# A change to a kernel

A Trainium2 kernel in Tile. Each change is traced through the code before it is run; then its result is given, and at the end why.

## The inputs

From the reference program:

~~~python
D_MODEL = 1024
BATCH = 1
SEQ = 512
DEPTH = 1
DEC_BATCH = 1
DEC_SEQ = 32
PAST_LEN = 128
CHUNK = 64
PLE_DIM = 256
M_HEADS = 4
M_INNER = 2 * D_MODEL
M_HD = M_INNER // M_HEADS
CONV_W = 4
H_EXPAND = 128
H_WIDTH = D_MODEL
H_HEADS = H_WIDTH // H_EXPAND
IN_SIZES = (M_INNER, M_INNER, M_INNER, M_HEADS, M_HEADS, H_WIDTH, H_WIDTH, H_WIDTH, H_WIDTH, D_MODEL, D_MODEL)
N_IN = 3 * M_INNER + 2 * M_HEADS + 4 * H_WIDTH + 2 * D_MODEL
EPS = 1e-6
kernel_name = 'mlstm_hgrn2_gated_stream_step'
_drawn_inputs = setup_inputs
def setup_inputs(seed: int = 0) -> dict:
    key = jax.random.key(seed)
    ks = jax.random.split(key, 32)
    nrm = lambda k, s, sc: jax.random.normal(k, s, jnp.float32) * sc
    return {
        'x_prompt': nrm(ks[0], (BATCH, SEQ, D_MODEL), 1.0),
        'x_sample': nrm(ks[1], (DEC_BATCH, DEC_SEQ, D_MODEL), 1.0),
        'state_conv': nrm(ks[2], (DEPTH, DEC_BATCH, CONV_W - 1, M_INNER), 1.0),
        'state_mlstm_C': nrm(ks[3], (DEPTH, DEC_BATCH, M_HEADS, M_HD, M_HD), 0.05),
        'state_mlstm_n': nrm(ks[4], (DEPTH, DEC_BATCH, M_HEADS, M_HD), 0.05),
        'state_mlstm_m': nrm(ks[5], (DEPTH, DEC_BATCH, M_HEADS), 1.0),
        'state_hgrn': nrm(ks[6], (DEPTH, DEC_BATCH, H_HEADS, H_EXPAND, H_EXPAND), 0.1),
        'p_prompt': nrm(ks[7], (DEPTH, BATCH, SEQ, PLE_DIM), 1.0),
        'p_sample': nrm(ks[8], (DEPTH, DEC_BATCH, DEC_SEQ, PLE_DIM), 1.0),
        'norm_g': 1.0 + nrm(ks[9], (DEPTH, D_MODEL), 0.1),
        'w_in': nrm(ks[10], (DEPTH, D_MODEL, N_IN), D_MODEL ** -0.5),
        'b_ig': nrm(ks[11], (DEPTH, M_HEADS), 0.1),
        'b_fg': jnp.linspace(3.0, 6.0, M_HEADS)[None, :] + nrm(ks[12], (DEPTH, M_HEADS), 0.1),
        'conv_w': nrm(ks[13], (DEPTH, CONV_W, M_INNER), CONV_W ** -0.5),
        'conv_b': nrm(ks[14], (DEPTH, M_INNER), 0.02),
        'w_qm': nrm(ks[15], (DEPTH, M_HEADS, M_HD, M_HD), M_HD ** -0.5),
        'w_km': nrm(ks[16], (DEPTH, M_HEADS, M_HD, M_HD), M_HD ** -0.5),
        'mnorm_g': 1.0 + nrm(ks[17], (DEPTH, M_INNER), 0.1),
        'm_skip': 1.0 + nrm(ks[18], (DEPTH, M_INNER), 0.1),
        'w_brm': nrm(ks[19], (DEPTH, M_INNER, D_MODEL), M_INNER ** -0.5),
        'hgrn_lb': nrm(ks[20], (DEPTH + 1, H_WIDTH), 0.1),
        'hnorm_g': 1.0 + nrm(ks[21], (DEPTH, H_WIDTH), 0.1),
        'w_brh': nrm(ks[22], (DEPTH, H_WIDTH, D_MODEL), H_WIDTH ** -0.5),
        'w_out': nrm(ks[23], (DEPTH, D_MODEL, D_MODEL), D_MODEL ** -0.5),
        'w_ple': nrm(ks[24], (DEPTH, PLE_DIM, D_MODEL), PLE_DIM ** -0.5),
        'w_pg': nrm(ks[25], (DEPTH, D_MODEL, D_MODEL), D_MODEL ** -0.5),
        'final_g': 1.0 + nrm(ks[26], (D_MODEL,), 0.1),
    }
def setup_inputs(seed=0):
    import zlib
    import numpy as np
    out = dict(_drawn_inputs(seed))
    spreads = {}
    factors = {'state_hgrn': 8.0, 'm_skip': 3.442}
    for name, (base, spread) in spreads.items():
        noise = np.random.default_rng([zlib.crc32(name.encode()), seed]).standard_normal(out[name].shape)
        drawn = base * np.exp(spread * noise) if base else spread * noise
        out[name] = __import__('jax').numpy.asarray(drawn.astype(out[name].dtype))
    for name, factor in factors.items():
        out[name] = (out[name] * factor).astype(out[name].dtype)
    return out
~~~

## The kernel

This version passes the check below. Parts that the changes do not touch are left out, as marked.

~~~python
from contextlib import ExitStack
import numpy as np
import concourse.bass as bass
import concourse.tile as tile
from concourse import mybir
from concourse._compat import with_exitstack
F32 = mybir.dt.float32
F32R = mybir.dt.float32r
I32 = mybir.dt.int32
U8 = mybir.dt.uint8
AF = mybir.ActivationFunctionType
ALU = mybir.AluOpType
P = 128
D = 1024
KD = D // P
NS = 32
NP = 512
T = NS + NP
TH = T // 2
MH = 4
HD = 512
KH = HD // P
HH = 8
NB = NP // P
VW = HD + 4
VH = VW // 2
EPS = 1e-6
NEG = -1e30
HB = NP // 2 + NS
LEVELS = (1, 2, 4, 8, 16, 32, 64)
SLOT = 550
NSLOT = 27
NEVAC = 17
NRAWBUF = 3
NRAW = 3
V_NG, V_FG, V_CW, V_CB, V_MG, V_SK, V_LB, V_HG, V_CS = 0, 8, 16, 80, 96, 112, 128, 144, 152
NV = 200
@with_exitstack
def hybrid_step(ctx: ExitStack, tc: tile.TileContext, a, o):
    nc = tc.nc
    V, S, G, PE = nc.vector, nc.scalar, nc.gpsimd, nc.tensor
    cp = ctx.enter_context(tc.tile_pool(name="cp", bufs=1))
    wp = ctx.enter_context(tc.tile_pool(name="wp", bufs=3))
    sp = ctx.enter_context(tc.tile_pool(name="sp", bufs=NSLOT))
    tp = ctx.enter_context(tc.tile_pool(name="tp", bufs=2))
    pd = ctx.enter_context(tc.tile_pool(name="pd", bufs=2, space=bass.MemoryType.PSUM))
    pa = ctx.enter_context(tc.tile_pool(name="pa", bufs=2, space=bass.MemoryType.PSUM))
    dr = ctx.enter_context(tc.tile_pool(name="dr", bufs=1, space=bass.MemoryType.DRAM))
    def slot(name, dt=F32):
        return sp.tile([P, SLOT], dt, tag="s", name=name)
    def eslot(name, dt=F32):
        return sp.tile([P, SLOT], dt, tag="e", name=name, bufs=NEVAC)
    def small(name, shape, dt=F32, bufs=2):
        return tp.tile(shape, dt, tag=name, name=name, bufs=bufs)
    def two(ap):
        return ap.rearrange("p (a b) -> p a b", a=2)
    def pdense(name):
        return pd.tile([P, 2, 512], F32, tag="d", name=name)
    def paux(name):
        return pa.tile([P, 2, 512], F32, tag="a", name=name)
    def split(src, name):
        hi, lo = slot(name + "h", F32R), slot(name + "l", F32R)
        S.copy(hi[:, :T], src)
        V.tensor_tensor(lo[:, :T], src, hi[:, :T].bitcast(F32), ALU.subtract)
        return hi, lo
    def weight(src, name, cols=1024):
        raw = wp.tile([P, 1024], F32, tag="wr", name=name + "r", bufs=NRAWBUF)
        nc.sync.dma_start(raw[:, :cols], src)
        hi = wp.tile([P, 1024], F32R, tag="wh", name=name + "h")
        lo = wp.tile([P, 1024], F32R, tag="wl", name=name + "l")
        S.copy(hi[:, :cols], raw[:, :cols])
        V.tensor_tensor(lo[:, :cols], raw[:, :cols], hi[:, :cols].bitcast(F32), ALU.subtract)
        return hi, lo
    def dense(w, off, step, m, xs, name, cut=TH, ps=None):
        ps = pdense(name) if ps is None else ps
        n = len(xs)
        halves = (slice(0, cut), slice(cut, T))
        for k, (xh, xl) in enumerate(xs):
            for j, (ww, xx) in enumerate(((w[0], xh), (w[0], xl), (w[1], xh))):
                for b, c in enumerate(halves):
                    PE.matmul(
                        ps[:m, b, : c.stop - c.start],
                        ww[:, off + k * step : off + k * step + m],
                        xx[:, c],
                        start=(k == 0 and j == 0),
                        stop=(k == n - 1 and j == 2),
                    )
        return ps[:m, :, :TH] if cut == TH else ps
    def rsqrt(y, v, p, n, iters=3):
        t = small("rsq_t", [P, 8], I32)
        u = small("rsq_u", [P, 8])
        V.tensor_scalar(t[:p, :n], v.bitcast(I32), 1, None, ALU.logical_shift_right)
        V.tensor_scalar(y.bitcast(I32), t[:p, :n], -1, 0x5F3759DF, ALU.mult, ALU.add)
        for _ in range(iters):
            V.tensor_tensor(u[:p, :n], y, y, ALU.mult)
            V.scalar_tensor_tensor(u[:p, :n], u[:p, :n], -0.5, v, ALU.mult, ALU.mult)
            V.scalar_tensor_tensor(y, u[:p, :n], 1.5, y, ALU.add, ALU.mult)
    vec = cp.tile([P, NV], F32, name="vec")
    nc.sync.dma_start(vec, a["vec"])
    xt, wu = [], []
    WQ = 512
    def part(f, q):
        while len(wu) <= f:
            wu.append(tuple(wp.tile([P, 1024], d, tag="w" + n, name=f"wu{len(wu)}{n}", bufs=3) for n, d in (("r", F32), ("h", F32R), ("l", F32R))))
        nc.sync.dma_start(wu[f][0][:, q * WQ : (q + 1) * WQ], a["w_in"][f, :, q * WQ : (q + 1) * WQ])
    def part_split(f, q):
        raw, hi, lo = (t[:, q * WQ : (q + 1) * WQ] for t in wu[f])
        S.copy(hi, raw)
        V.tensor_tensor(lo, raw, hi.bitcast(F32), ALU.subtract)
# ... lines 110 to 116 left out
    ident = cp.tile([P, P], F32, name="ident")
    nc.scalar.dma_start(ident, a["ident"])
    gv = cp.tile([MH, 3], F32, name="gv")
    nc.scalar.dma_start(gv, a["gv"])
    ones = cp.tile([P, 2], F32, name="ones")
    G.memset(ones, 1.0)
    zero4 = cp.tile([P, 4], F32, name="zero4")
    G.memset(zero4, 0.0)
    one4 = cp.tile([P, 4], F32, name="one4")
    G.memset(one4, 0.0)
    G.memset(one4[:, 0:1], 1.0)
    def vcol(i):
        return vec[:, i : i + 1]
    def rms_cols(acc, blocks, name):
        pc = paux(name + "pc")
        n = len(blocks)
        st = small("rms_s", [P, 8])
# ... lines 134 to 147 left out
    def bcast(out, r, i, m):
        PE.matmul(out, r[:m, i : i + 1].to_broadcast([m, P]), ident[:m, :m], start=True, stop=True)
# ... lines 150 to 183 left out
    bcast(pb[:, 1, 0:NS], r, 0, NS)
    rb = slot("rb")
    S.copy(rb[:, NS:T], pb[:, 0, :])
    S.copy(rb[:, :NS], pb[:, 1, :NS])
    uacc = []
    for f in range(len(wu)):
        ps = pdense(f"u{f}") if f < 2 else paux(f"u{f}")
        uacc.append(dense(wu[f][1:], 0, P, P, x0, f"u{f}", ps=ps))
    uin = [conv_in(f, acc, True) for f, acc in enumerate(uacc)]
    xs = []
    for k in range(KD):
        t = xt[k]
        V.scalar_tensor_tensor(t[:, :T], t[:, :T], vcol(V_NG + k), rb[:, :T], ALU.mult, ALU.mult)
        xh = cp.tile([P, T], F32R, name=f"xh{k}")
        xl = cp.tile([P, T], F32R, name=f"xl{k}")
        S.copy(xh, t[:, :T])
        G.tensor_tensor(xl, t[:, :T], xh.bitcast(F32), ALU.subtract)
        xs.append((xh, xl))
    uo = cp.tile([P, 16, 2, 3], F32, name="uo")
    ya = [cp.tile([P, T], F32, name=f"ya{f}") for f in range(KD)]
    st8 = [dict() for _ in range(MH)]
    def pick(out, op, base, chan, step, keep, fill):
        G.memset(out, keep)
        G.affine_select(
            out=out, in_=out, compare_op=op, fill=fill, base=base, pattern=[[step, P]], channel_multiplier=chan
        )
    cmask = cp.tile([P, P], F32, name="cmask")
    pick(cmask, ALU.is_ge, 0, -1, 1, 0.0, NEG)
    anti = cp.tile([P, P], F32, name="anti")
    pick(anti, ALU.not_equal, 1 - P, 1, 1, 0.0, 1.0)
    tri = cp.tile([P, 2, P], F32, name="tri")
    pick(tri[:, 0, :], ALU.is_gt, 0, 1, -1, 1.0, 0.0)
    pick(tri[:, 1, :], ALU.is_gt, 0, -1, 1, 1.0, 0.0)
    sxt = cp.tile([P, P], F32, name="sxt")
    nc.gpsimd.dma_start(sxt, a["sxt"])
    lmask = cp.tile([P, len(LEVELS), HB], U8, name="lmask")
    for i, c in enumerate(LEVELS):
        V.tensor_scalar(
            lmask[:, i, : 2 * P].rearrange("p (b t) -> p b t", b=2),
            sxt.rearrange("p (o t) -> p o t", o=1).to_broadcast([P, 2, P]),
            float(c),
            None,
            ALU.is_ge,
        )
        V.tensor_scalar(lmask[:, i, 2 * P :], sxt[:, :NS], float(c), None, ALU.is_ge)
    def stage_u(h):
        cc, cs = [], []
        for f in range(KH):
            ft = h * KH + f
            if ft < len(uin):
                ub = uin[ft]
            else:
                raw = ft < NRAW
                w = weight(a["w_in"][ft], f"wu{ft}")
                ub = conv_in(ft, dense(w, 0, P, P, x0 if raw else xs, f"u{ft}"), raw)
            G.tensor_copy(uo[:, ft, 0, :], ub[:, 547:550])
            G.tensor_copy(uo[:, ft, 1, :], ub[:, 32:35])
            cv = slot(f"cv{ft}")
            V.tensor_scalar(cv[:, :547], ub[:, :547], vcol(V_CW + 4 * ft), vcol(V_CB + ft), ALU.mult, ALU.add)
            for j in range(1, 4):
                V.scalar_tensor_tensor(
                    cv[:, :547], ub[:, j : j + 547], vcol(V_CW + 4 * ft + j), cv[:, :547], ALU.mult, ALU.add
                )
            c = slot(f"c{ft}")
# ... lines 248 to 251 left out
        st8[h].update(cc=cc, cs=cs)
    def stage_gates():
        wg = weight(a["w_gate"], "wg", cols=KD * 36)
        gp = dense(wg, 0, 36, 36, xs, "gates")
        def row(name, w=T):
            return cp.tile([MH, w], F32, name=name)
# ... lines 258 to 266 left out
        S.activation(e, e, AF.Ln, bias=1.0)
# ... lines 268 to 279 left out
        for b in range(1, NB):
            V.tensor_copy(d0[:, NS + b * P : NS + b * P + 1], ble(b - 1))
        m = slot("m")[:MH, :T]
        V.tensor_tensor_scan(m[:, :NS], d0[:, :NS], rr[0][:, :NS], gv[:, 2:3], ALU.add, ALU.max)
        V.tensor_tensor_scan(m[:, NS:], d0[:, NS:], rr[0][:, NS:], 0.0, ALU.add, ALU.max)
        em = slot("em")[:MH, :T]
        V.tensor_tensor(em, bl, m, ALU.add)
        mo = small("mo", [MH, 2])
        V.tensor_copy(mo[:, 0:1], em[:, T - 1 : T])
        V.tensor_copy(mo[:, 1:2], em[:, NS - 1 : NS])
        nc.scalar.dma_start(o["m"], mo)
        S.activation(em, em, AF.Exp, scale=-1.0)
        for i in range(1, NB):
            for b in range(NB - i):
                c = slice(NS + b * P, NS + (b + 1) * P)
                V.tensor_scalar(rr[i][:, c], rr[i - 1][:, c], ble(b + i - 1), None, ALU.add)
        nm = slot("nmrow")[:MH]
        wir = small("wir", [MH, NS], bufs=1)
        V.tensor_scalar(nm[:, :T], m, -1.0, None, ALU.mult)
        S.activation(wir, m[:, :NS], AF.Exp, bias=gv[:, 2:3], scale=-1.0)
        wl = slot("wl")[:MH, :T]
        for b in range(NB):
            c = slice(NS + b * P, NS + (b + 1) * P)
            S.activation(wl[:, c], rr[NB - 1 - b][:, c], AF.Exp, bias=nm[:, T - 1 : T])
        S.activation(wl[:, :NS], rr[0][:, :NS], AF.Exp, bias=nm[:, NS - 1 : NS])
        nm_d = dr.tile([MH, T + NS], F32, name="nm_d")
        nc.scalar.dma_start(nm_d[:, :T], nm[:, :T])
        nc.scalar.dma_start(nm_d[:, T:], wir)
        pc = paux("cols")
        srcs = [(rr[i], b) for i in range(NB) for b in range(NB - i)] + [(wl, b) for b in range(NB)] + [(em, b) for b in range(NB)]
        for i, (r, b) in enumerate(srcs):
            PE.transpose(pc[:, 0, 4 * i : 4 * i + 4], r[:, NS + b * P : NS + (b + 1) * P], ident[:MH, :MH])
        for i, r in enumerate((rr[0], wl, em)):
            PE.transpose(pc[:NS, 1, 4 * i : 4 * i + 4], r[:, :NS], ident[:MH, :MH])
        col = cp.tile([P, 18, MH], F32, name="col")
        V.tensor_copy(col.rearrange("p a b -> p (a b)"), pc[:, 0, :72])
        cols = cp.tile([NS, 3, MH], F32, name="cols")
        V.tensor_copy(cols.rearrange("p a b -> p (a b)"), pc[:NS, 1, :12])
        combo = {}
        for i in range(NB):
            for b in range(NB - i):
                combo[(b, b + i)] = len(combo)
        return nm_d, col, cols, combo
    def stage_decay(h):
        bc = tp.tile([P, T + NS], F32, tag="bc", name=f"bc{h}")
        nc.scalar.dma_start(bc, nm_d[h : h + 1, :].to_broadcast([P, T + NS]))
        d01 = [slot(f"dm{h}0"), slot(f"dm{h}1")]
        d2 = slot(f"dm{h}2")
        dj = [d01[0][:, 0:512], d01[1][:, 0:384], d2[:, 0:256], d2[:, 256:384]]
        ds = d2[:NS, 384 : 384 + NS]
        for j in range(NB):
            V.tensor_tensor(dj[j][:, :P], bc[:, NS + j * P : NS + (j + 1) * P], cmask, ALU.add)
        V.tensor_tensor(ds, bc[:NS, :NS], cmask[:NS, :NS], ALU.add)
        for j in range(NB):
            for i in range(j, NB):
                d = dj[j][:, (i - j) * P : (i - j + 1) * P]
                src = d if i == j else bc[:, NS + i * P : NS + (i + 1) * P]
                S.activation(d, src, AF.Exp, bias=col[:, combo[(j, i)], h : h + 1])
        S.activation(ds, ds, AF.Exp, bias=cols[:, 0, h : h + 1])
        wi = cp.tile([P, NS], F32, name=f"wi{h}")
        G.tensor_copy(wi, bc[:, T : T + NS])
        st8[h].update(dj=dj, ds=ds, wi=wi)
    def stage_qk(h):
        cs, dj, ds, wi = (st8[h][k] for k in ("cs", "dj", "ds", "wi"))
        kf, ks = [], []
        for u in range(2):
            w = weight(a["w_km"][h, u], f"wk{h}{u}")
            for f in range(2):
                acc = dense(w, f * P, 256, P, cs, f"k{h}{u}{f}")
                t = eslot(f"kf{h}{u}{f}")
                S.mul(two(t[:, :T]), acc, HD**-0.5)
                kf.append(t)
                kh, kl = slot(f"kh{h}{u}{f}", F32R), slot(f"kl{h}{u}{f}", F32R)
                V.tensor_copy(kh[:, :NP], t[:, NS:T])
                V.tensor_tensor(kl[:, :NP], t[:, NS:T], kh[:, :NP].bitcast(F32), ALU.subtract)
                ks.append((kh, kl))
        ksm = small("ksm", [P, KH * NS])
        for f in range(KH):
            G.tensor_copy(ksm[:, f * NS : (f + 1) * NS], kf[f][:, :NS])
        qs, qf, qw = [], small("qf", [P, (KH - 1) * NS + P], bufs=1), small("qw", [P, KH * NS])
        for u in range(2):
            w = weight(a["w_qm"][h, u], f"wq{h}{u}")
            for f in range(2):
                acc = dense(w, f * P, 256, P, cs, f"q{h}{u}{f}")
                i = u * 2 + f
                qh, ql = eslot(f"qh{h}{i}", F32R), eslot(f"ql{h}{i}", F32R)
                S.copy(two(qh[:, :T]), acc)
                V.tensor_tensor(two(ql[:, :T]), acc, two(qh[:, :T].bitcast(F32)), ALU.subtract)
                S.copy(qf[:, i * NS : i * NS + P], acc[:, 0, :P])
                G.tensor_tensor(qw[:, i * NS : (i + 1) * NS], qf[:, i * NS : (i + 1) * NS], wi, ALU.mult)
                qs.append((qh, ql))
        sh2, sl2 = slot(f"sh2{h}", F32R), slot(f"sl2{h}", F32R)
        st = []
        for j in range(NB):
            pn = paux(f"sc{h}{j}")
            n = NP - j * P
            for f in range(KH):
                for i, (x, y) in enumerate(((0, 0), (0, 1), (1, 0))):
                    PE.matmul(
                        pn[:, 0, :n],
                        ks[f][x][:, j * P : (j + 1) * P],
                        qs[f][y][:, NS + j * P : T],
                        start=(f == 0 and i == 0),
                        stop=(f == KH - 1 and i == 2),
                    )
            V.tensor_tensor(dj[j], pn[:, 0, :n], dj[j], ALU.mult)
            if j < 2:
                sh, sl = slot(f"sh{h}{j}", F32R)[:, :n], slot(f"sl{h}{j}", F32R)[:, :n]
            else:
                sh, sl = (x[:, (j - 2) * 256 : (j - 2) * 256 + n] for x in (sh2, sl2))
            S.copy(sh, dj[j])
            V.tensor_tensor(sl, dj[j], sh.bitcast(F32), ALU.subtract)
            st.append((sh, sl))
        pn = paux(f"scs{h}")
        for f in range(KH):
            PE.matmul(
                pn[:NS, 0, :NS],
                ksm[:, f * NS : (f + 1) * NS],
                qf[:, f * NS : (f + 1) * NS],
                start=(f == 0),
                stop=(f == KH - 1),
            )
        dss = small("dss", [NS, NS])
        V.tensor_tensor(dss, pn[:NS, 0, :NS], ds, ALU.mult)
        st8[h].update(kf=kf, st=st, dss=dss, qw=qw)
    def stage_vd(h):
        vt = []
        for f in range(KH):
            ft = h * KH + f
            w = weight(a["w_in"][16 + ft], f"wv{ft}")
            acc = dense(w, 0, P, P, xs, f"v{ft}")
            t = eslot(f"vt{ft}")
            S.copy(two(t[:, :T]), acc)
            vt.append(t)
        st8[h]["vt"] = vt
    def stage_v(h):
        kf = st8[h]["kf"]
        kw = []
        for b in range(NB):
            pt = paux(f"kt{h}{b}")
            for f in range(KH):
                PE.transpose(pt[:, 0, f * P : (f + 1) * P], kf[f][:, NS + b * P : NS + (b + 1) * P], ident)
            kh, kl = slot(f"kwh{h}{b}", F32R), slot(f"kwl{h}{b}", F32R)
            wc = col[:, 10 + b, h : h + 1]
            S.mul(kh[:, :HD], pt[:, 0, :], wc)
            V.scalar_tensor_tensor(kl[:, :HD], pt[:, 0, :], wc, kh[:, :HD].bitcast(F32), ALU.mult, ALU.subtract)
            kw.append((kh, kl))
        pt = paux(f"kts{h}")
        for f in range(KH):
            PE.transpose(pt[:NS, 0, f * P : (f + 1) * P], kf[f][:, :NS], ident)
        kws = small("kws", [NS, HD], bufs=1)
        S.mul(kws, pt[:NS, 0, :], cols[:, 1, h : h + 1])
        c0 = kf
        for f in range(KH):
            nc.sync.dma_start(c0[f][:, :VW], a["C0"][h, f])
        vt = st8[h]["vt"]
        vv = []
        for b in range(NB):
            pt = paux(f"vt{h}{b}")
            for f in range(KH):
                PE.transpose(pt[:, 0, f * P : (f + 1) * P], vt[f][:, NS + b * P : NS + (b + 1) * P], ident)
            vh, vl = slot(f"vh{h}{b}", F32R), slot(f"vl{h}{b}", F32R)
            S.copy(vh[:, :HD], pt[:, 0, :])
            V.tensor_tensor(vl[:, :HD], pt[:, 0, :], vh[:, :HD].bitcast(F32), ALU.subtract)
            G.tensor_copy(vh[:, HD:VW], one4)
            G.tensor_copy(vl[:, HD:VW], zero4)
            vv.append((vh, vl))
        pt = paux(f"vts{h}")
        for f in range(KH):
            PE.transpose(pt[:NS, 0, f * P : (f + 1) * P], vt[f][:, :NS], ident)
        vs = small("vs", [NS, VW], bufs=1)
        S.copy(vs[:NS, :HD], pt[:NS, 0, :])
        G.tensor_copy(vs[:NS, HD:VW], one4[:NS])
        st8[h].update(vv=vv, vs=vs, kws=kws, c0=c0)
        for f in range(KH):
            pn = paux(f"C{h}{f}")
            for b in range(NB):
                for j, (x, y) in enumerate(((0, 0), (0, 1), (1, 0))):
                    for g in range(2):
                        PE.matmul(
                            pn[:, g, :VH],
                            kw[b][x][:, f * P : (f + 1) * P],
                            vv[b][y][:, g * VH : (g + 1) * VH],
                            start=(b == 0 and j == 0),
                            stop=(b == NB - 1 and j == 2),
                        )
            t = slot(f"Co{h}{f}")
            S.copy(two(t[:, :VW]), pn[:, :, :VH])
            nc.sync.dma_start(o["Cp"][h, f], t[:, :VW])
    def stage_num(h):
        st, dss, qw, vv, vs, kws, c0, wi = (st8[h][k] for k in ("st", "dss", "qw", "vv", "vs", "kws", "c0", "wi"))
        yb = []
        stt = small("stat", [P, NB + 1, 2])
        den = small("den", [P, NB + 1])
        emc = small("emc", [P, NB + 1])
        V.memset(stt[:, NB, :], 1.0)
        V.memset(den[:, NB : NB + 1], 1.0)
        V.memset(emc[:, NB : NB + 1], 1.0)
        V.tensor_copy(emc[:, :NB], col[:, 14:18, h])
        V.tensor_copy(emc[:NS, NB : NB + 1], cols[:, 2, h : h + 1])
        for i in range(NB + 1):
            pn = paux(f"nm{h}{i}")
            if i < NB:
                p = P
                for j in range(i + 1):
                    for q, (x, y) in enumerate(((0, 0), (0, 1), (1, 0))):
                        for g in range(2):
                            PE.matmul(
                                pn[:, g, :VH],
                                st[j][x][:, (i - j) * P : (i - j + 1) * P],
                                vv[j][y][:, g * VH : (g + 1) * VH],
                                start=(j == 0 and q == 0),
                                stop=(j == i and q == 2),
                            )
            else:
                p = NS
                for g in range(2):
                    for f in range(KH):
                        PE.matmul(
                            pn[:NS, g, :VH],
                            qw[:, f * NS : (f + 1) * NS],
                            c0[f][:, g * VH : (g + 1) * VH],
                            start=(f == 0),
                            stop=False,
                        )
                    PE.matmul(pn[:NS, g, :VH], dss, vs[:NS, g * VH : (g + 1) * VH], start=False, stop=True)
            y = slot(f"y{h}{i}")
            S.copy(two(y[:p, :VW]), pn[:p, :, :VH])
            bs = small("bs", [P, 6])
            V.bn_stats(bs[:p], y[:p, :HD])
            V.bn_aggr(stt[:p, i, :], bs[:p])
            V.tensor_copy(den[:p, i : i + 1], y[:p, HD : HD + 1])
            yb.append(y)
        n5 = NB + 1
        V.scalar_tensor_tensor(den, den, -1.0, den, ALU.mult, ALU.max)
        V.tensor_tensor(den, den, emc, ALU.max)
        V.reciprocal(den, den)
        vr, rs = small("vr", [P, n5]), small("rs", [P, n5])
        V.tensor_tensor(vr, stt[:, :, 1], den, ALU.mult)
        V.tensor_tensor(vr, vr, den, ALU.mult)
        V.tensor_scalar(vr, vr, EPS, None, ALU.add)
        rsqrt(rs, vr, P, n5)
        V.tensor_tensor(rs, rs, den, ALU.mult)
        for i in range(n5):
            p = P if i < NB else NS
            V.tensor_scalar(yb[i][:p, :HD], yb[i][:p, :HD], stt[:p, i, 0:1], rs[:p, i : i + 1], ALU.subtract, ALU.mult)
        st8[h].update(yb=yb)
        for f in range(KH):
            pn = paux(f"Cs{h}{f}")
            for g in range(2):
                PE.matmul(
                    pn[:, g, :VH],
                    kws[:NS, f * P : (f + 1) * P],
                    vs[:NS, g * VH : (g + 1) * VH],
                    start=True,
                    stop=True,
                )
            V.scalar_tensor_tensor(
                two(c0[f][:, :VW]), two(c0[f][:, :VW]), wi[:, NS - 1 : NS], pn[:, :, :VH], ALU.mult, ALU.add
            )
            nc.sync.dma_start(o["Cs"][h, f], c0[f][:, :VW])
    def stage_z(h):
        cc, yb = st8[h]["cc"], st8[h]["yb"]
        hs = []
        for f in range(KH):
            ft = h * KH + f
            w = weight(a["w_in"][32 + ft], f"wz{ft}")
            acc = dense(w, 0, P, P, xs, f"z{ft}")
            z = eslot(f"z{ft}")
            S.activation(two(z[:, :T]), acc, AF.Silu)
            pt = paux(f"yt{ft}")
            for b in range(NB):
                PE.transpose(pt[:, 0, b * P : (b + 1) * P], yb[b][:, f * P : (f + 1) * P], ident)
            PE.transpose(pt[:, 1, :NS], yb[NB][:NS, f * P : (f + 1) * P], ident[:NS, :NS])
            c = cc[f]
            S.mul(c[:, :T], c[:, :T], vcol(V_SK + ft))
            g = vcol(V_MG + ft)
            V.scalar_tensor_tensor(c[:, NS:T], pt[:, 0, :], g, c[:, NS:T], ALU.mult, ALU.add)
            V.scalar_tensor_tensor(c[:, :NS], pt[:, 1, :NS], g, c[:, :NS], ALU.mult, ALU.add)
            V.tensor_tensor(c[:, :T], c[:, :T], z[:, :T], ALU.mult)
            hs.append(split(c[:, :T], f"hm{ft}"))
        st8[h].update(hs=hs)
    def stage_br(h):
        hs = st8[h]["hs"]
        for u in range(4):
            w = weight(a["w_brm"][h, u], f"wbm{h}{u}")
            for f in range(2):
                acc = dense(w, f * P, 256, P, hs, f"ya{h}{u}{f}")
                y = ya[u * 2 + f]
                if h == 0:
                    S.copy(two(y), acc)
                else:
                    V.tensor_tensor(two(y), acc, two(y), ALU.add)
        st8[h].clear()
    stage_u(0)
    nm_d, col, cols, combo = stage_gates()
# ... lines 576 to 588 left out
    lb, lc = cp.tile([P, HH], F32, name="lb"), cp.tile([P, HH], F32, name="lc")
# ... lines 590 to 599 left out
    NA = NP // 2
    def unrev(t):
        return t[:, HB - 1 :: -1]
    def view(t, off, dims):
        base = t[:, 0:T]
        return bass.AP(base.tensor, base.offset + off, [list(base.ap[0])] + [list(d) for d in dims])
# ... lines 606 to 608 left out
    for h in range(HH):
        lbc, lcc = lb[:, h : h + 1], lc[:, h : h + 1]
        w = weight(a["w_in"][56 + h], f"wf{h}")
        acc = dense(w, 0, P, P, xs, f"f{h}", cut=HB)
# ... lines 613 to 620 left out
        acc = dense(w, 0, P, P, xs, f"qh{h}", cut=HB)
# ... lines 622 to 629 left out
        acc = dense(w, 0, P, P, xs, f"i{h}", cut=HB)
# ... lines 631 to 634 left out
        acc = dense(w, 0, P, P, xs, f"g{h}")
# ... lines 636 to 638 left out
        pn = paux(f"pd{h}")
# ... lines 640 to 645 left out
        at = tp.tile([P, HB], F32, tag="bc", name=f"at{h}")
# ... lines 647 to 650 left out
        for li, c in enumerate(LEVELS):
            smp = c < NS
            n = HB if smp else NA
            km = tp.tile([P, NA], F32, tag="vs", name=f"km{h}{c}", bufs=1)
# ... lines 655 to 667 left out
            if smp:
                PE.matmul(pn[:NS, 0, NA:HB], kk[:, csmp], qq[:, csmp], start=True, stop=True)
            V.copy_predicated(at[:, :NA], lmask[:, li, :NA], pn[:, 0, :NA])
            if smp:
                V.copy_predicated(at[:NS, NA:HB], lmask[:NS, li, NA:HB], pn[:NS, 0, NA:HB])
            nb, na = n // (2 * c), NA // (2 * c)
            tb = told[:, : 2 * nb].rearrange("p (n t) -> p n t", t=2)
            ta = told[:, told.shape[-1] - 2 * na :].rearrange("p (n t) -> p n t", t=2)
            tn = ttmp[:, base : base + nb + na]
            for t, lo, m, first, o_ in ((tb, 0, nb, 1, 0), (ta, HB, na, 0, nb)):
                qv = qq[:, lo : lo + 2 * c * m].rearrange("p (n t c) -> p n t c", t=2, c=c)
                kv = kk[:, lo : lo + 2 * c * m].rearrange("p (n t c) -> p n t c", t=2, c=c)
                tf_ = t[:, :, first : first + 1].to_broadcast([P, m, c])
                tl_ = t[:, :, 1 - first : 2 - first].to_broadcast([P, m, c])
                V.tensor_tensor(qv[:, :, 1 - first, :], qv[:, :, 1 - first, :], tf_, ALU.mult)
                V.tensor_tensor(kv[:, :, first, :], kv[:, :, first, :], tl_, ALU.mult)
# ... lines 684 to 688 left out
        aa = tp.tile([P, 2, 2, P], F32, tag="kws", name=f"aa{h}", bufs=1)
        for j in range(2):
            G.tensor_tensor(
                aa[:, j],
                at[:, :NA].rearrange("p (b t) -> p b t", b=2),
                tri[:, j : j + 1, :].to_broadcast([P, 2, P]),
                ALU.mult,
            )
        G.tensor_tensor(at[:NS, NA:], at[:NS, NA:], tri[:NS, 0, :NS], ALU.mult)
        kt, it = kk[:, :NP], ii[:, :NP]
        kts, its = small("kts", [NS, P]), small("its", [NS, P])
        for src, dst, dss in ((kk, kt, kts), (ii, it, its)):
            pt = paux(f"ht{h}")
            for b, (c, _, _) in enumerate(chunks):
                PE.transpose(pt[:, 0, b * P : (b + 1) * P], src[:, c], ident)
            PE.transpose(pt[:NS, 1, :P], src[:, csmp], ident)
            S.copy(dst, pt[:, 0, :])
            S.copy(dss, pt[:NS, 1, :P])
        s0 = small("s0", [P, P])
        nc.sync.dma_start(s0, a["S0"][h])
        pu = paux(f"su{h}")
        for b in range(NB):
            c = slice(b * P, (b + 1) * P)
            PE.matmul(pu[:, 0, c], kt[:, c], it[:, c], start=True, stop=True)
        PE.matmul(pu[:, 1, :P], kts, its, start=True, stop=True)
        sb = tf
        V.tensor_copy(sb[:, :P], pu[:, 0, :P])
        for b, ti in ((1, 0), (2, 2), (3, 3)):
            V.scalar_tensor_tensor(
                sb[:, b * P : (b + 1) * P],
                sb[:, (b - 1) * P : b * P],
                told[:, ti : ti + 1],
                pu[:, 0, b * P : (b + 1) * P],
                ALU.mult,
                ALU.add,
            )
        nc.sync.dma_start(o["Sp"][h], sb[:, (NB - 1) * P : NP])
        sn = small("sn", [P, P])
        V.scalar_tensor_tensor(sn, s0, tsmp, pu[:, 1, :P], ALU.mult, ALU.add)
        nc.sync.dma_start(o["Ss"][h], sn)
        po = paux(f"ho{h}")
        for b, (c, i, j) in enumerate(chunks):
            d = slice(b * P, (b + 1) * P)
            PE.matmul(po[:, 0, d], aa[:, j, i, :], it[:, d], start=True, stop=(b == 0))
            if b:
                PE.matmul(po[:, 0, d], qq[:, c], sb[:, (b - 1) * P : b * P], start=False, stop=True)
        PE.matmul(po[:NS, 1, :P], at[:NS, NA:HB], its, start=True, stop=False)
        PE.matmul(po[:NS, 1, :P], qq[:, csmp], s0, start=False, stop=True)
        ov = kq
        osb = small("osb", [NS, P])
        for b in range(NB):
            d = slice(b * P, (b + 1) * P)
            V.scalar_tensor_tensor(ov[:, d], it[:, d], dg[:, b : b + 1], po[:, 0, d], ALU.mult, ALU.add)
        V.scalar_tensor_tensor(osb, its, dg[:NS, 4:5], po[:NS, 1, :P], ALU.mult, ALU.add)
        hv, hr = small("hv", [P, 5]), small("hr", [P, 5])
        V.memset(hv, 1.0)
        osq = small("osq", [P, P], bufs=1)
        for b in range(NB):
            S.activation(osq, ov[:, b * P : (b + 1) * P], AF.Square, accum_out=hv[:, b : b + 1])
        S.activation(osq[:NS], osb, AF.Square, accum_out=hv[:NS, NB : NB + 1])
        V.tensor_scalar(hv, hv, 1.0 / P, EPS, ALU.mult, ALU.add)
        rsqrt(hr, hv, P, 5)
        V.tensor_tensor(
            ov[:, :NP].rearrange("p (b e) -> p b e", b=NB),
            ov[:, :NP].rearrange("p (b e) -> p b e", b=NB),
            hr[:, :NB].rearrange("p (b o) -> p b o", o=1).to_broadcast([P, NB, P]),
            ALU.mult,
        )
        V.tensor_scalar(osb, osb, hr[:NS, NB : NB + 1], None, ALU.mult)
        pt = paux(f"hoT{h}")
        for b, (_, _, j) in enumerate(chunks):
            PE.transpose(pt[:, 0, b * P : (b + 1) * P], ov[:, b * P : (b + 1) * P], ident if j else anti)
        PE.transpose(pt[:, 1, :NS], osb, anti[:NS, P - NS :])
        g = vcol(V_HG + h)
        ob = slot(f"ob{h}")
        V.scalar_tensor_tensor(ob[:, NS:T], pt[:, 0, :], g, gg[:, NS:T], ALU.mult, ALU.mult)
        V.scalar_tensor_tensor(ob[:, :NS], pt[:, 1, :NS], g, gg[:, :NS], ALU.mult, ALU.mult)
        obf.append(ob)
    gbs = []
    for f in range(KD):
        w = weight(a["w_in"][80 + f], f"wga{f}")
        acc = dense(w, 0, P, P, xs, f"ga{f}")
        t = eslot(f"ga{f}")
        S.activation(two(t[:, :T]), acc, AF.Sigmoid)
        V.tensor_tensor(ya[f], ya[f], t[:, :T], ALU.mult)
        w = weight(a["w_in"][88 + f], f"wgb{f}")
        acc = dense(w, 0, P, P, xs, f"gb{f}")
        t = eslot(f"gb{f}")
        S.activation(two(t[:, :T]), acc, AF.Sigmoid)
        gbs.append(t)
# ... lines 779 to 783 left out
    def ple_units(n):
        for f in range(len(ple), len(ple) + n):
            w = weight(a["w_ple"][f], f"wple{f}", cols=2 * P)
            acc = dense(w, 0, P, P, ps_, f"ple{f}")
            t = eslot(f"pleo{f}")
            S.copy(two(t[:, :T]), acc)
            ple.append(t)
# ... lines 791 to 795 left out
        acc = dense(w, 0, P, P, obs, f"yb{f}")
# ... lines 797 to 799 left out
        yh, yl = ys[f]
# ... lines 801 to 808 left out
        acc = dense(w, 0, P, P, ys, f"o{f}")
# ... lines 810 to 813 left out
    for b in range(2):
        c = slice(b * TH, (b + 1) * TH)
        acc = None
# ... lines 817 to 838 left out
        for f in range(KD):
            t = h1[f][:, c]
            V.scalar_tensor_tensor(t, t, vcol(V_FG + f), pb[:, 0, :TH], ALU.mult, ALU.mult)
            nc.sync.dma_start(o["y"][f, :, c], t)
def _units(w, cols):
    k, f = w.shape
    return np.ascontiguousarray(
        w.reshape(k // P, P, f // cols, cols).transpose(2, 1, 0, 3).reshape(f // cols, P, k // P * cols)
    )
def _chan(v):
    return v.reshape(-1, P).T
def kernel(**inputs):
# ... lines 851 to 867 left out
    c0 = np.zeros((MH, HD, VW), np.float32)
# ... lines 869 to 900 left out
    ins = {k: nc.dram_tensor("in_" + k, v.shape, mybir.dt.from_np(v.dtype), kind="ExternalInput").ap() for k, v in arrays.items()}
    res = {k: nc.dram_tensor("out_" + k, s, F32, kind="ExternalOutput").ap() for k, s in outs.items()}
# ... lines 903 to 920 left out
~~~

## The check

Each version is built for the chip and then run in the instruction-level simulator with its race detector on. The run must end, and the outputs must be finite and agree with the reference within bounds. A version can fail by a data race, a semaphore race, a deadlock, NaN or inf, wrong values, a read of memory that it has not written, or a refusal by the build. The simulator fills memory that was never written with NaN and refuses most reads of bytes that still belong to an earlier tile. Tile gives a tile its slot at its first write; tiles of one tag take their slots in the order in which the code first writes them, while other ready work may be reordered; a deadlock over slots is found when the kernel is built.

## Change 1, to the kernel above

~~~diff
--- before.py
+++ after.py
@@ -50,8 +50,8 @@
         return sp.tile([P, SLOT], dt, tag="s", name=name)
     def eslot(name, dt=F32):
         return sp.tile([P, SLOT], dt, tag="e", name=name, bufs=NEVAC)
-    def small(name, shape, dt=F32, bufs=2):
-        return tp.tile(shape, dt, tag=name, name=name, bufs=bufs)
+    def small(name, shape, dt=F32, bufs=2, tag=None):
+        return tp.tile(shape, dt, tag=tag or name, name=name, bufs=bufs)
     def two(ap):
         return ap.rearrange("p (a b) -> p a b", a=2)
     def pdense(name):
@@ -211,6 +211,11 @@
     pick(cmask, ALU.is_ge, 0, -1, 1, 0.0, NEG)
     anti = cp.tile([P, P], F32, name="anti")
     pick(anti, ALU.not_equal, 1 - P, 1, 1, 0.0, 1.0)
+    cmask3 = cp.tile([3 * NS, NS], F32, name="cmask3")
+    vone = cp.tile([3 * NS, 4], F32, name="vone")
+    for i in range(3):
+        G.tensor_copy(cmask3[i * NS : (i + 1) * NS], cmask[:NS, :NS])
+        G.tensor_copy(vone[i * NS : (i + 1) * NS], (one4, zero4, one4)[i][:NS])
     tri = cp.tile([P, 2, P], F32, name="tri")
     pick(tri[:, 0, :], ALU.is_gt, 0, 1, -1, 1.0, 0.0)
     pick(tri[:, 1, :], ALU.is_gt, 0, -1, 1, 1.0, 0.0)
@@ -310,11 +315,13 @@
         for i, (r, b) in enumerate(srcs):
             PE.transpose(pc[:, 0, 4 * i : 4 * i + 4], r[:, NS + b * P : NS + (b + 1) * P], ident[:MH, :MH])
         for i, r in enumerate((rr[0], wl, em)):
-            PE.transpose(pc[:NS, 1, 4 * i : 4 * i + 4], r[:, :NS], ident[:MH, :MH])
+            r3 = eslot(f"r3{i}")[:MH, : 3 * NS].rearrange("p (o t) -> p o t", o=3)
+            V.tensor_copy(r3, r[:, :NS].rearrange("p (o t) -> p o t", o=1).to_broadcast([MH, 3, NS]))
+            PE.transpose(pc[: 3 * NS, 1, 4 * i : 4 * i + 4], r3.rearrange("p o t -> p (o t)"), ident[:MH, :MH])
         col = cp.tile([P, 18, MH], F32, name="col")
         V.tensor_copy(col.rearrange("p a b -> p (a b)"), pc[:, 0, :72])
-        cols = cp.tile([NS, 3, MH], F32, name="cols")
-        V.tensor_copy(cols.rearrange("p a b -> p (a b)"), pc[:NS, 1, :12])
+        cols = cp.tile([3 * NS, 3, MH], F32, name="cols")
+        V.tensor_copy(cols.rearrange("p a b -> p (a b)"), pc[: 3 * NS, 1, :12])
         combo = {}
         for i in range(NB):
             for b in range(NB - i):
@@ -326,10 +333,10 @@
         d01 = [slot(f"dm{h}0"), slot(f"dm{h}1")]
         d2 = slot(f"dm{h}2")
         dj = [d01[0][:, 0:512], d01[1][:, 0:384], d2[:, 0:256], d2[:, 256:384]]
-        ds = d2[:NS, 384 : 384 + NS]
+        ds = d2[: 3 * NS, 384 : 384 + NS]
         for j in range(NB):
             V.tensor_tensor(dj[j][:, :P], bc[:, NS + j * P : NS + (j + 1) * P], cmask, ALU.add)
-        V.tensor_tensor(ds, bc[:NS, :NS], cmask[:NS, :NS], ALU.add)
+        V.tensor_tensor(ds, bc[: 3 * NS, :NS], cmask3, ALU.add)
         for j in range(NB):
             for i in range(j, NB):
                 d = dj[j][:, (i - j) * P : (i - j + 1) * P]
@@ -339,6 +346,11 @@
         wi = cp.tile([P, NS], F32, name=f"wi{h}")
         G.tensor_copy(wi, bc[:, T : T + NS])
         st8[h].update(dj=dj, ds=ds, wi=wi)
+    def triple(src, name):
+        t = small(name, [P, KH, 3, NS], bufs=1)
+        for f in range(KH):
+            G.tensor_copy(t[:, f], src[f][:, :NS].rearrange("p (o t) -> p o t", o=1).to_broadcast([P, 3, NS]))
+        return t.rearrange("p f o t -> p f (o t)")
     def stage_qk(h):
         cs, dj, ds, wi = (st8[h][k] for k in ("cs", "dj", "ds", "wi"))
         kf, ks = [], []
@@ -353,10 +365,8 @@
                 V.tensor_copy(kh[:, :NP], t[:, NS:T])
                 V.tensor_tensor(kl[:, :NP], t[:, NS:T], kh[:, :NP].bitcast(F32), ALU.subtract)
                 ks.append((kh, kl))
-        ksm = small("ksm", [P, KH * NS])
-        for f in range(KH):
-            G.tensor_copy(ksm[:, f * NS : (f + 1) * NS], kf[f][:, :NS])
-        qs, qf, qw = [], small("qf", [P, (KH - 1) * NS + P], bufs=1), small("qw", [P, KH * NS])
+        ksm = triple(kf, "ksm")
+        qs, qf, qw = [], small("qf", [P, KH * NS]), small("qw", [P, KH, 2, NS], F32R)
         for u in range(2):
             w = weight(a["w_qm"][h, u], f"wq{h}{u}")
             for f in range(2):
@@ -365,8 +375,12 @@
                 qh, ql = eslot(f"qh{h}{i}", F32R), eslot(f"ql{h}{i}", F32R)
                 S.copy(two(qh[:, :T]), acc)
                 V.tensor_tensor(two(ql[:, :T]), acc, two(qh[:, :T].bitcast(F32)), ALU.subtract)
-                S.copy(qf[:, i * NS : i * NS + P], acc[:, 0, :P])
-                G.tensor_tensor(qw[:, i * NS : (i + 1) * NS], qf[:, i * NS : (i + 1) * NS], wi, ALU.mult)
+                qi = qf[:, i * NS : (i + 1) * NS]
+                S.copy(qi, acc[:, 0, :NS])
+                qt = small("qt", [P, NS])
+                G.tensor_tensor(qt, qi, wi, ALU.mult)
+                G.tensor_copy(qw[:, i, 0], qt)
+                G.tensor_tensor(qw[:, i, 1], qt, qw[:, i, 0].bitcast(F32), ALU.subtract)
                 qs.append((qh, ql))
         sh2, sl2 = slot(f"sh2{h}", F32R), slot(f"sl2{h}", F32R)
         st = []
@@ -393,15 +407,17 @@
         pn = paux(f"scs{h}")
         for f in range(KH):
             PE.matmul(
-                pn[:NS, 0, :NS],
-                ksm[:, f * NS : (f + 1) * NS],
+                pn[: 3 * NS, 0, :NS],
+                ksm[:, f],
                 qf[:, f * NS : (f + 1) * NS],
                 start=(f == 0),
                 stop=(f == KH - 1),
             )
-        dss = small("dss", [NS, NS])
-        V.tensor_tensor(dss, pn[:NS, 0, :NS], ds, ALU.mult)
-        st8[h].update(kf=kf, st=st, dss=dss, qw=qw)
+        dss = small("dss", [3 * NS, NS], F32R)
+        V.tensor_tensor(ds, pn[: 3 * NS, 0, :NS], ds, ALU.mult)
+        V.tensor_copy(dss, ds)
+        V.tensor_tensor(dss[2 * NS :], ds[2 * NS :], dss[2 * NS :].bitcast(F32), ALU.subtract)
+        st8[h].update(kf=kf, st=st, dss=dss, qw=qw, ksm=ksm)
     def stage_vd(h):
         vt = []
         for f in range(KH):
@@ -413,7 +429,7 @@
             vt.append(t)
         st8[h]["vt"] = vt
     def stage_v(h):
-        kf = st8[h]["kf"]
+        kf, ksm = st8[h]["kf"], st8[h]["ksm"]
         kw = []
         for b in range(NB):
             pt = paux(f"kt{h}{b}")
@@ -426,9 +442,12 @@
             kw.append((kh, kl))
         pt = paux(f"kts{h}")
         for f in range(KH):
-            PE.transpose(pt[:NS, 0, f * P : (f + 1) * P], kf[f][:, :NS], ident)
-        kws = small("kws", [NS, HD], bufs=1)
-        S.mul(kws, pt[:NS, 0, :], cols[:, 1, h : h + 1])
+            PE.transpose(pt[: 3 * NS, 0, f * P : (f + 1) * P], ksm[:, f], ident)
+        kws = small("kws", [3 * NS, HD], F32R, bufs=1)
+        wc = cols[:, 1, h : h + 1]
+        S.mul(kws, pt[: 3 * NS, 0, :], wc)
+        lo = slice(2 * NS, 3 * NS)
+        V.scalar_tensor_tensor(kws[lo], pt[lo, 0, :], wc[lo], kws[lo].bitcast(F32), ALU.mult, ALU.subtract)
         c0 = kf
         for f in range(KH):
             nc.sync.dma_start(c0[f][:, :VW], a["C0"][h, f])
@@ -445,11 +464,14 @@
             G.tensor_copy(vl[:, HD:VW], zero4)
             vv.append((vh, vl))
         pt = paux(f"vts{h}")
-        for f in range(KH):
-            PE.transpose(pt[:NS, 0, f * P : (f + 1) * P], vt[f][:, :NS], ident)
-        vs = small("vs", [NS, VW], bufs=1)
-        S.copy(vs[:NS, :HD], pt[:NS, 0, :])
-        G.tensor_copy(vs[:NS, HD:VW], one4[:NS])
+        vsm = triple(vt, "vsm")
+        for f in range(KH):
+            PE.transpose(pt[: 3 * NS, 0, f * P : (f + 1) * P], vsm[:, f], ident)
+        vs = small("vs", [3 * NS, VW], F32R, bufs=1)
+        S.copy(vs[:, :HD], pt[: 3 * NS, 0, :])
+        G.tensor_copy(vs[:, HD:VW], vone)
+        lo = slice(NS, 2 * NS)
+        V.tensor_tensor(vs[lo, :HD], pt[lo, 0, :], vs[lo, :HD].bitcast(F32), ALU.subtract)
         st8[h].update(vv=vv, vs=vs, kws=kws, c0=c0)
         for f in range(KH):
             pn = paux(f"C{h}{f}")
@@ -469,6 +491,12 @@
     def stage_num(h):
         st, dss, qw, vv, vs, kws, c0, wi = (st8[h][k] for k in ("st", "dss", "qw", "vv", "vs", "kws", "c0", "wi"))
         yb = []
+        c0s = []
+        for f in range(KH):
+            ch, cl = slot(f"c0h{h}{f}", F32R), slot(f"c0l{h}{f}", F32R)
+            S.copy(ch[:, :VW], c0[f][:, :VW])
+            V.tensor_tensor(cl[:, :VW], c0[f][:, :VW], ch[:, :VW].bitcast(F32), ALU.subtract)
+            c0s.append((ch, cl))
         stt = small("stat", [P, NB + 1, 2])
         den = small("den", [P, NB + 1])
         emc = small("emc", [P, NB + 1])
@@ -476,7 +504,7 @@
         V.memset(den[:, NB : NB + 1], 1.0)
         V.memset(emc[:, NB : NB + 1], 1.0)
         V.tensor_copy(emc[:, :NB], col[:, 14:18, h])
-        V.tensor_copy(emc[:NS, NB : NB + 1], cols[:, 2, h : h + 1])
+        V.tensor_copy(emc[:NS, NB : NB + 1], cols[:NS, 2, h : h + 1])
         for i in range(NB + 1):
             pn = paux(f"nm{h}{i}")
             if i < NB:
@@ -493,18 +521,24 @@
                             )
             else:
                 p = NS
+                for f in range(KH):
+                    for x, m in ((0, 2), (1, 1)):
+                        for g in range(2):
+                            PE.matmul(
+                                pn[: m * NS, g, :VH],
+                                qw[:, f, :m].rearrange("p o t -> p (o t)"),
+                                c0s[f][x][:, g * VH : (g + 1) * VH],
+                                start=(f == 0 and x == 0),
+                                stop=False,
+                            )
                 for g in range(2):
-                    for f in range(KH):
-                        PE.matmul(
-                            pn[:NS, g, :VH],
-                            qw[:, f * NS : (f + 1) * NS],
-                            c0[f][:, g * VH : (g + 1) * VH],
-                            start=(f == 0),
-                            stop=False,
-                        )
-                    PE.matmul(pn[:NS, g, :VH], dss, vs[:NS, g * VH : (g + 1) * VH], start=False, stop=True)
+                    PE.matmul(pn[:NS, g, :VH], dss, vs[:, g * VH : (g + 1) * VH], start=False, stop=True)
             y = slot(f"y{h}{i}")
             S.copy(two(y[:p, :VW]), pn[:p, :, :VH])
+            if i == NB:
+                yl = slot(f"yl{h}")
+                S.copy(two(yl[:p, :VW]), pn[NS : 2 * NS, :, :VH])
+                V.tensor_tensor(y[:p, :VW], y[:p, :VW], yl[:p, :VW], ALU.add)
             bs = small("bs", [P, 6])
             V.bn_stats(bs[:p], y[:p, :HD])
             V.bn_aggr(stt[:p, i, :], bs[:p])
@@ -529,8 +563,8 @@
             for g in range(2):
                 PE.matmul(
                     pn[:, g, :VH],
-                    kws[:NS, f * P : (f + 1) * P],
-                    vs[:NS, g * VH : (g + 1) * VH],
+                    kws[:, f * P : (f + 1) * P],
+                    vs[:, g * VH : (g + 1) * VH],
                     start=True,
                     stop=True,
                 )
@@ -696,7 +730,8 @@
             )
         G.tensor_tensor(at[:NS, NA:], at[:NS, NA:], tri[:NS, 0, :NS], ALU.mult)
         kt, it = kk[:, :NP], ii[:, :NP]
-        kts, its = small("kts", [NS, P]), small("its", [NS, P])
+        kit = small("kit", [NS, 2, P], tag="qw")
+        kts, its = kit[:, 0], kit[:, 1]
         for src, dst, dss in ((kk, kt, kts), (ii, it, its)):
             pt = paux(f"ht{h}")
             for b, (c, _, _) in enumerate(chunks):
@@ -704,7 +739,7 @@
             PE.transpose(pt[:NS, 1, :P], src[:, csmp], ident)
             S.copy(dst, pt[:, 0, :])
             S.copy(dss, pt[:NS, 1, :P])
-        s0 = small("s0", [P, P])
+        s0 = small("s0", [P, P], tag="qf")
         nc.sync.dma_start(s0, a["S0"][h])
         pu = paux(f"su{h}")
         for b in range(NB):
@@ -723,7 +758,7 @@
                 ALU.add,
             )
         nc.sync.dma_start(o["Sp"][h], sb[:, (NB - 1) * P : NP])
-        sn = small("sn", [P, P])
+        sn = small("sn", [P, P], bufs=1)
         V.scalar_tensor_tensor(sn, s0, tsmp, pu[:, 1, :P], ALU.mult, ALU.add)
         nc.sync.dma_start(o["Ss"][h], sn)
         po = paux(f"ho{h}")
@@ -742,7 +777,7 @@
         V.scalar_tensor_tensor(osb, its, dg[:NS, 4:5], po[:NS, 1, :P], ALU.mult, ALU.add)
         hv, hr = small("hv", [P, 5]), small("hr", [P, 5])
         V.memset(hv, 1.0)
-        osq = small("osq", [P, P], bufs=1)
+        osq = small("osq", [P, P], bufs=1, tag="vsm")
         for b in range(NB):
             S.activation(osq, ov[:, b * P : (b + 1) * P], AF.Square, accum_out=hv[:, b : b + 1])
         S.activation(osq[:NS], osb, AF.Square, accum_out=hv[:NS, NB : NB + 1])
~~~

### Trace

1. Hunks in order.
 - `small` gains a `tag` argument.
 - New constants `cmask3` [96,32] and `vone` [96,4], filled by GpSimd.
 - `stage_gates`: three `eslot` tiles `r3{i}`, transposes to 96 partitions, `cols` [96,3,4].
 - `stage_decay`: `ds` grows to 96 partitions of `d2`, columns 384:416.
 - `triple` builds [P,4,3,32] tiles (`ksm`, `vsm`, bufs=1).
 - `stage_qk`: `qf` is narrower with two buffers; `qw` is [P,4,2,32] F32R; `qt` is new; `dss` is [96,32] F32R.
 - `stage_v`: `kws` and `vs` have 96 partitions in F32R.
 - `stage_num`: eight `slot` tiles `c0h`/`c0l`, a split matmul, and a slot `yl`. The `Cs` product contracts over 96 rows.
 - HGRN loop: `kit` on tag "qw", `s0` on tag "qf", `osq` on tag "vsm", `sn` bufs=1.

2. Constants and columns. `vone` gets `one4, zero4, one4` in its three blocks, and all three sources are written earlier. `cmask3` reads `cmask[:NS, :NS]` after `pick(cmask, ...)`. Each `r3` is [4,3,32], written by `V.tensor_copy`, then transposed to `pc[: 3 * NS, 1, 4*i : 4*i+4]`. All 12 columns that `cols` copies are written on 96 partitions. `emc` now takes `cols[:NS, ...]`, so shapes agree.

3. Does the taller `ds` meet `dj`? `dj[3]` is `d2[:, 256:384]` and `ds` starts at column 384, ending at 416 of 550: disjoint. `bc` is broadcast to 128 partitions by its DMA, so `bc[: 3 * NS, :NS]` is filled, and the bias `cols[:, 0, h : h + 1]` has 96 rows. That region is sound.

4. Arithmetic of the three blocks. `dss` holds hi, hi, lo: `V.tensor_copy(dss, ds)` rounds every row, then rows 64:96 become the residue. `vs` holds hi, lo, hi: rows 32:64 become `pt - hi`. A contraction over 96 rows therefore gives hi·hi + hi·lo + lo·hi. `kws` follows `dss`. The narrow VectorE instructions start all operands in one quadrant (64, or 32), so their SBUF inputs cannot begin in different quadrants. The values are right.

5. Does the initial-state product lose a partial sum? For f=0, x=0 the start matmul writes 64 partitions of bank g: rows 0:32 hold hi·hi, rows 32:64 lo·hi. Then x=1 writes 32 partitions without start and adds hi·lo. For f=1 to 3 nothing has start. `dss` adds to rows 0:32. The Trainium skill's PSUM page says that a start matmul clears its bank over the quadrants it writes and that `last_mm` has no effect on hardware, so rows 32:64 with no closing stop still hold their sum. `yl` brings them to partition 0 and adds them. No term is missing.

6. Space by tags, bytes per partition: `ksm` +512, `qf` +128, `qw` +1024, `qt` +256, `vsm` +1536, constants about +144; `kts`/`its` -2048, `s0` -1024, `sn` -512, `osq` -512. The sum is about -496. `kit` needs 1024 bytes, equal to a `qw` tile; `s0` needs 512, equal to `qf`. There is no growth to speak of.

7. Can the longer-lived `ksm` (bufs=1) block? It is now read in `stage_v(h)`, and the next write is in `stage_qk(h+1)`. The calling order is in lines left out, so this remains unjudged.

8. Slots of tag "s": NSLOT = 27. The four lines that fill `cc` and `cs` are left out, but both `cv` and `c` are `slot` tiles and `stage_z` reads `cc[f]` at full width, so `cc` appears to hold four "s" slots until `stage_z`. A cross-check is the peak of `stage_v`: `cc` 4, `st` 6 (`sh`/`sl` for j=0 and j=1, plus `sh2`, `sl2`), `kw` 8, `vv` 8, one `Co`: 27, exactly the constant. The count fits.

9. The same count in `stage_num(0)`. `kw` ends with the `C{h}{f}` matmuls, and each `Co` ends with its store. Left: `cc` 4 + `st` 6 + `vv` 8 = 18. Before the change the five `y` tiles made at most 23. Now the `c0s` loop comes first: `ch, cl = slot(...), slot(...)` for f=0 to 3 takes 8, giving 26. These are first written before any `y`, since one tag is first written in code order.

10. Which releases are possible as the i loop runs?
 - i=0: `nm00` is multiplied and `S.copy(two(y[:p, :VW]), ...)` takes slot 27 for `y0`. `yb.append(y)` keeps it until `stage_z`.
 - i=1: `y1` needs a 28th slot.
 - `st[0]`, `st[1]`, `sh2`/`sl2` are all read at i=3, by `st[j][x][:, (i - j) * P : ...]` with j from 0 to 3.
 - `vv[0]` to `vv[3]` are all read at i=3.
 - `c0s` is read only at i=4.
 - `cc` is read in `stage_z`.
 Nothing ends before i=3.

11. Could reordering run i=3 before `y1`? `paux` has two slots of tag "a", first written in order. After `y0` is copied, `nm01` and `nm02` can hold them. `nm03` needs the slot of `nm01`, which is freed only after `S.copy` into `y1`. `y1` waits for an "s" slot that only the `nm03` or `nm04` matmuls can free. The cycle is closed: `y1` → slot → matmuls of i=3 → PSUM slot → copy of `nm01` → `y1`. Work from another stage holding "s" slots would only shorten the supply.

12. Remaining places: `yl` would come after i=3, where `st` and `vv` are free, so it adds no further pressure. `s0` on "qf", `kit` on "qw" and `osq` on "vsm" come in the HGRN loop, after the heads' readers in code order as far as printed. None yields an earlier fault.

13. Weighing: the numbers of the split come out right, and space does not grow. The slot cycle in the first `stage_num` holds on every schedule, given `cc` in tag "s", which the 27 of `stage_v` supports. The forecast is that the build finds a deadlock over the "s" slots at `y1` of head 0, before any simulation. The remaining doubt is the left-out lines that fill `cc`.

Verdict before the run: it deadlocks (chance of passing: 6 in 100).

### Result

The version deadlocked.

~~~text
DeadlockException: Deadlock detected!
Tile stat_5275 (needed by I-5278, InstMemset from kernel.py::503) is waiting for a slot of tag 'stat' (without tag= or offset=, a tile's tag is its name) of pool 'tp' (bufs=2); all of that tag's slots are held by stat_1591, stat_3433.
Tile den_5276 (needed by I-5279, InstMemset from kernel.py::504) is waiting for a slot of tag 'den' (without tag= or offset=, a tile's tag is its name) of pool 'tp' (bufs=2); all of that tag's slots are held by den_1592, den_3434.
Tile emc_5277 (needed by I-5280, InstMemset from kernel.py::505) is waiting for a slot of tag 'emc' (without tag= or offset=, a tile's tag is its name) of pool 'tp' (bufs=2); all of that tag's slots are held by emc_1593, emc_3435.
Tile hv_9088 (needed by I-9090, InstMemset from kernel.py::779) is waiting for a slot of tag 'hv' (without tag= or offset=, a tile's tag is its name) of pool 'tp' (bufs=2); all of that tag's slots are held by hv_8218, hv_8653.
Tile bc3_6262 (needed by I-6263, InstDMACopy from kernel.py::332) is waiting for a slot of tag 'bc' of pool 'tp' (bufs=2); all of that tag's slots are held by bc1_2578, bc2_4420.
Tile vs_3301 (needed by I-3303, InstTensorCopy from kernel.py::472) is waiting for a slot of tag 'vs' (without tag= or offset=, a tile's tag is its name) of pool 'tp' (bufs=1); all of that tag's slots are held by vs_1459.
Tile y01_1625 (needed by I-1626, InstTensorCopy from kernel.py::537) is waiting for a slot of tag 's' of pool 'sp' (bufs=27); all of that tag's slots are held by c0_483, c0h00_1575, c0h01_1579, c0h02_1583, c0h03_1587, c0l00_1576, c0l01_1580, c0l02_1584, c0l03_1588, c1_497, c2_511, c3_586, sh00_1294, sh01_1312, sh20_1278, sl00_1295, sl01_1313, sl20_1279, vh00_1410, vh01_1421, vh02_1432, vh03_1443, vl00_1411, vl01_1422, vl02_1433, vl03_1444, y00_1606.
Tile nm03_1656 (needed by I-1657, InstMatmult from kernel.py::515) is waiting for a slot of tag 'a' of pool 'pa' (bufs=2); all of that tag's slots are held by nm01_1612, nm02_1631.
[cut]
~~~

## Why change 1 failed

Another version passed the same check. Against the failing version:

~~~diff
--- before.py
+++ after.py
@@ -493,7 +493,7 @@
         yb = []
         c0s = []
         for f in range(KH):
-            ch, cl = slot(f"c0h{h}{f}", F32R), slot(f"c0l{h}{f}", F32R)
+            ch, cl = eslot(f"c0h{h}{f}", F32R), eslot(f"c0l{h}{f}", F32R)
             S.copy(ch[:, :VW], c0[f][:, :VW])
             V.tensor_tensor(cl[:, :VW], c0[f][:, :VW], ch[:, :VW].bitcast(F32), ALU.subtract)
             c0s.append((ch, cl))
@@ -521,18 +521,20 @@
                             )
             else:
                 p = NS
-                for f in range(KH):
-                    for x, m in ((0, 2), (1, 1)):
-                        for g in range(2):
+                for g in range(2):
+                    v = slice(g * VH, (g + 1) * VH)
+                    for f in range(KH):
+                        last = f == KH - 1
+                        if last:
+                            PE.matmul(pn[:NS, g, :VH], dss, vs[:, v], start=False, stop=False)
+                        for x, m in ((1, 1), (0, 2)) if last else ((0, 2), (1, 1)):
                             PE.matmul(
                                 pn[: m * NS, g, :VH],
                                 qw[:, f, :m].rearrange("p o t -> p (o t)"),
-                                c0s[f][x][:, g * VH : (g + 1) * VH],
+                                c0s[f][x][:, v],
                                 start=(f == 0 and x == 0),
-                                stop=False,
+                                stop=(last and x == 0),
                             )
-                for g in range(2):
-                    PE.matmul(pn[:NS, g, :VH], dss, vs[:, g * VH : (g + 1) * VH], start=False, stop=True)
             y = slot(f"y{h}{i}")
             S.copy(two(y[:p, :VW]), pn[:p, :, :VH])
             if i == NB:
~~~

The added loop `ch, cl = slot(f"c0h{h}{f}", F32R), slot(f"c0l{h}{f}", F32R)` puts eight tiles in tag "s" before the first `y`, and after that loop only the i=NB pass reads them.

The message's holders are `c0` to `c3` (4), `sh`/`sl` 00, 01 and 20 (6), `vh`/`vl` (8), `c0h`/`c0l` (8) and `y00_1606` (1): 27, all of `NSLOT`. So `y01_1625` has no slot. The `st` and `vv` tiles are read through i=3, the `c0s` tiles at i=NB, and the `c` tiles and `y00` wait for later use.

The i=3 matmuls need PSUM tile `nm03_1656`, but tag "a" has two slots, held by `nm01_1612` and `nm02_1631`. `nm01` is freed by the copy into `y01`. That closes the cycle. The waits on `stat`, `vs`, `bc` and `hv` are likely consequences.

The rule comes from the code and the message: tiles awaiting a slot must not hold up the reads that would free one.

The repair's `eslot` moves the eight to tag "e" (`NEVAC = 17`). Then 18 plus `y0` to `y3` is 22 before the i=3 tiles are released. This cures the cycle rather than silencing the check.

On a chip. The build stops while the instructions are being ordered, so no program exists and nothing reaches a chip.

The trace in hindsight. The forecast was right. Steps 9 to 11 decided it: 26 slots, then `y0` as the 27th, then the PSUM slot cycle. The message prints the same 27 holders and the same pair `nm01`, `nm02`.

Step 8 rested on the left-out lines that fill `cc` and `cs`; the printed holders `c0_483`, `c1_497`, `c2_511` and `c3_586` settle that doubt. Steps 7 and 12 rested partly on the left-out calling order.

Step 5's missing stop on rows 32:64 is not run, so the result does not settle whether the checker would object to it.

To carry over. When a change adds tiles to a shared tag ahead of a loop, count every tile of that tag held until a late trip, and check whether the PSUM tiles of that late trip wait for a copy that itself needs a slot of the tag.
